# A change to a kernel

A Trainium2 kernel in raw Bass. Each change is traced through the code before it is run; then its result is given, and at the end why.

## The inputs

From the reference program:

~~~python
D_MODEL = 1024
BATCH = 1
SEQ = 256
DEPTH = 1
CHUNK = 64
EPS = 1e-6
GLA_HEADS = 4
GLA_DK = 128
GLA_DV = 128
GLA_LOWRANK = 16
GLA_TAU = 16.0
GLA_QK = GLA_HEADS * GLA_DK
GLA_V = GLA_HEADS * GLA_DV
SGU_GROUPS = 4
SGU_GROUP_DIM = 128
SGU_BLOCK = 128
SGU_W = SGU_GROUPS * SGU_GROUP_DIM
PEER_HEADS = 8
PEER_DKEY = 256
PEER_NKEYS = 128
PEER_TOPK = 16
PEER_EXPERTS = PEER_NKEYS * PEER_NKEYS
PEER_TOKEN_BLOCK = 128
IN_COLS = (GLA_QK, GLA_QK, GLA_V, GLA_V, GLA_LOWRANK, SGU_W, SGU_W, D_MODEL, D_MODEL)
IN_WIDTH = sum(IN_COLS)
ATTN_HEADS = 8
ATTN_QK_DIM = 32
ATTN_V_DIM = 2 * ATTN_QK_DIM
ATTN_WIDTH = ATTN_HEADS * ATTN_V_DIM
Q_BLOCK = 128
SSM_HEADS = 16
SSM_HEAD_DIM = 64
SSM_WIDTH = SSM_HEADS * SSM_HEAD_DIM
SSM_GROUPS = 2
SSM_HEADS_PER_GROUP = SSM_HEADS // SSM_GROUPS
SSM_STATE = 128
CONV_WIDTH = 4
CHUNK_2 = 128
MIX_WIDTH = ATTN_WIDTH + SSM_WIDTH
D_FF = 2816
Q_COLS = ATTN_HEADS * 2 * ATTN_QK_DIM
K_COLS = ATTN_HEADS * 2 * ATTN_QK_DIM
def setup_inputs(seed=0):
    out = dict(first_inputs(seed))
    for name, value in second_inputs(seed + 1).items():
        if name != "x":
            out[name + "_2"] = value
    return out
def setup_inputs(seed=0):
    import zlib
    import numpy as np
    out = dict(_drawn_inputs(seed))
    spreads = {}
    factors = {'gla_norm_g': 7.925,
     'sgu_ln_g': 11.824,
     'sgu_ln_b': 11.82,
     'sgu_b': 8.311,
     'lambda_q1_2': 8.0,
     'lambda_k1_2': 6.248,
     'lambda_k2_2': 45.925,
     'attn_subln_g_2': 3.068,
     'conv_b_2': 3.429,
     'ffn2_post_g_2': 3.571,
     'norm2_g': 2.829}
    for name, (base, spread) in spreads.items():
        noise = np.random.default_rng([zlib.crc32(name.encode()), seed]).standard_normal(out[name].shape)
        drawn = base * np.exp(spread * noise) if base else spread * noise
        out[name] = __import__('jax').numpy.asarray(drawn.astype(out[name].dtype))
    for name, factor in factors.items():
        out[name] = (out[name] * factor).astype(out[name].dtype)
    return out
~~~

## The kernel

This version passes the check below. Parts that the changes do not touch are left out, as marked.

~~~python
import math
from contextlib import ExitStack
import concourse.bass as bass
from concourse import mybir
P = 128
T, D = 256, 1024
NT, NK = T // P, D // P
RING = 3
PART = 1024
ITEM = 2 * PART
NBUF = 3
EPS = 1e-6
GLA_H, GLA_TAU, CH = 4, 16.0, 64
LOWR = 16
PEER_H, TOPK, NKEYS = 8, 16, 128
ONES = 8
# ... lines 17 to 21 left out
AT_H, AT_D, AT_V = 8, 32, 64
LAMBDA_INIT = 0.8 - 0.6 * math.exp(0.0)
SSM_H, SSM_G, SSM_P = 16, 2, 64
XC = 12
CONVW = 4
# ... lines 27 to 33 stand in the diff
MIX0 = FFA0 + FFI
RAW2 = MIX0 + 2 * 8
FFB0 = RAW2 + 2 * 3
ITEMS = FFB0 + FFI
S_WA, S_WB, S_WO, S_WQ, S_EXP = (4 * n for n in (10, 11, 12, 14, 18))
FIRST, BESIDE = 34, 32
EARLY = FIRST + BESIDE
S_G = S_EXP + FIRST
S_PRE = S_EXP + EARLY
S_LATE = S_EXP + 2 * EARLY
# ... lines 44 to 50 stand in the diff
COLS = {}
_at = 0
# ... lines 53 to 68 left out
def _use(*names_who):
    for name, who in names_who:
        USE_PART[name] = _parts - 1
        MAIN.append((name, who))
def _by_feature(a, b, wa, wb):
    _part(), _part(main=a), _use((a, wa)), _part(), _part(main=b), _use((b, wb))
# ... lines 75 to 120 left out
def _feed_forward(base, last):
# ... lines 122 to 125 left out
    _use(*[(f"{last}{i}", "dve") for i in range(4)])
assert _parts == S_FFA
# ... lines 128 to 143 stand in the diff
assert _parts == S_FFB
FFB_COUNT = _counted
# ... lines 146 to 156 left out
ITEM_SLOT = [ring_of(i, RING, I_G, I_PRE) for i in range(ITEMS)]
SPARE_BUF, SPARE_SLOT = (S_G + 2) % NBUF, (I_G + 2) % RING
# ... lines 159 to 168 stand in the diff
    _n += _k
STREAMS = {"n1": (0, "norm1"), "ya": (0, "gla"), "yb": (4, None), "mg": (0, None), "n2": (0, "norm2"),
           "ffa": (0, "ffa"), "mix": (0, "mix"), "ssm": (0, "ssm"), "ffb": (0, "ffb")}
STREAM_AT, _n = {}, 0
for _name, _k in TSTAGES:
# ... lines 174 to 180 stand in the diff
            row_ln, row_post, row_small, row_lam, out):
# ... lines 182 to 185 left out
    AX = mybir.AxisListType.X
# ... lines 187 to 189 left out
    with ctx:
        def sb(name, shape, dt=f32):
            return ctx.enter_context(nc.sbuf_tensor(name, shape, dt))
        def sem(name):
            return ctx.enter_context(nc.semaphore(name))
# ... lines 195 to 198 left out
        X = sb("X", [P, NT, D])
        XT = sb("XT", [P, NK, 2, T], f32r)
        XTh, XTl = XT[:, :, 0, :], XT[:, :, 1, :]
        HAh, HAl = sb("HAh", [P, 2, T], f32r), sb("HAl", [P, 2, T], f32r)
        sel = sb("sel", [P, 3, T])
        i1T, i2T, gT = sel[:, 0], sel[:, 1], sel[:, 2]
        ident = sb("ident", [P, P])
# ... lines 206 to 232 left out
        cut = Cut()
        XN = cut(NT, D)
# ... lines 235 to 241 left out
        cut = Cut(QP_AT)
        QP = cut(16, T)
        cut = Cut(CONST_AT)
# ... lines 245 to 251 left out
        cut = Cut(TAIL_AT)
        XB1 = cut(NK * T // 2).bitcast(bf16).rearrange("p (k t) -> p k t", k=NK)
        WB1 = cut(NBUF * PART // 2).bitcast(bf16).rearrange("p (b n) -> p b n", b=NBUF)
        IOTA = cut(P)
        cut = Cut(EARLY * T)
# ... lines 257 to 264 left out
        cut = Cut(EARLY * T)
# ... lines 266 to 273 left out
        cut = Cut()
        XN2 = cut(NT, D)
        XRAW = cut(XC, T + CONVW - 1)
        XBC = cut(XC, T)
# ... lines 278 to 284 stand in the diff
        YOFF = cut(D)
        BM = cut(2, P)
        CB = cut(4, P)
        MLE, MGT = cut(P), cut(P)
        DB = cut(384)
        WD = cut(NK, SSM_H)
        DT, DU, AD = cut(NT, SSM_H), cut(NT, SSM_H), cut(NT, SSM_H)
        ECUM = cut(3, SSM_H)
        SMALL = cut(3, SSM_H)
        LAM = cut(4, AT_D)
        LS = cut(8)
        AMAX, ASUM = cut(16, 2), cut(16, 2)
        PG = cut(D)
# ... lines 298 to 315 stand in the diff
        ONE1 = [t[:, SPARE_BUF].rearrange("p (j c) -> p j c", j=ONES) for t in (whi, wlo)]
        ONE2 = raw[:, SPARE_SLOT].rearrange("p (b j c) -> p b j c", b=2, j=ONES)
        slot_ready = [sem(f"slot_ready{s}") for s in range(RING)]
        part_hi, part_lo, part_used = sem("part_hi"), sem("part_lo"), sem("part_used")
        raw_used, xt_hi, xt_lo, xt_b = sem("raw_used"), sem("xt_hi"), sem("xt_lo"), sem("xt_b")
# ... lines 321 to 323 left out
        pool_const, pool_const2 = sem("pool_const"), sem("pool_const2")
        dve_step, act_step, dve_hidden = sem("dve_step"), sem("act_step"), sem("dve_hidden")
        main_done = sem("main_done")
        main_read = {"act": sem("main_read_act"), "dve": sem("main_read_dve")}
        t_done = sem("t_done")
        t_read = [sem("t_read_0"), sem("t_read_1")]
# ... lines 330 to 334 left out
        ya_ready, vn_ready, yb_ready, merged, masked = (sem("ya_ready"), sem("vn_ready"), sem("yb_ready"),
                                                        sem("merged"), sem("masked"))
        top_shift, top_exp, sel_ready = sem("top_shift"), sem("top_exp"), sem("sel_ready")
        hot_ready, one_ready, one_scaled = sem("hot_ready"), sem("one_ready"), sem("one_scaled")
        beside_ones, beside_done = sem("beside_ones"), sem("beside_done")
        gate_mm, gate_out, gate_mul = sem("gate_mm"), sem("gate_out"), sem("gate_mul")
        h_sum, gate_sum = sem("h_sum"), sem("gate_sum")
        h_done, gelu_done, a_ready, a_used = sem("h_done"), sem("gelu_done"), sem("a_ready"), sem("a_used")
# ... lines 343 to 349 stand in the diff
                                                      sem("xds_ready"))
        w_ready, ssm_gated, ssm_sq, ssm_y = sem("w_ready"), sem("ssm_gated"), sem("ssm_sq"), sem("ssm_y")
        def bank(name):
            return ps[:, MAIN_AT[name] % 4]
        def claim(pe, name):
            i = MAIN_AT[name] - 4
            if i >= 0:
                who = MAIN[i][1]
                pe.wait_ge(main_read[who], reads_upto(i, who))
        def read_out(eng, name):
            i = MAIN_AT[name]
            who = MAIN[i][1]
            eng.wait_ge(main_read[who], reads_upto(i, who))
# ... lines 363 to 365 left out
        def t_bank(stage, j):
            return ps[:, 6 + (T_AT[stage] + j) % 2]
        def t_claim(pe, stage, j):
            i = T_AT[stage] + j - 2
            if i >= 0:
                t_read_wait(pe, i)
# ... lines 372 to 381 left out
        def t_read_all(eng, stage, pairs):
            last = T_AT[stage] + pairs - 1
            for i in ((last, last - 1) if pairs > 1 else (last,)):
                t_read_wait(eng, i)
        def t_mine(who, stage, pairs):
            return [j for j in range(pairs) if (T_AT[stage] + j) % 2 == who]
# ... lines 388 to 391 left out
        def buf(p):
            return PART_BUF[p]
# ... lines 394 to 403 left out
        def round_part(act, p):
            wait_loaded(act, item_of(p))
            if p >= NBUF:
# ... lines 407 to 420 stand in the diff
            eng.tensor_tensor(low_weights(p), half(item_of(p), p % 2), whi[:, buf(p), :].bitcast(f32),
                              ALU.subtract).then_inc(part_lo, 1)
# ... lines 423 to 475 left out
        def _(pool):
# ... lines 477 to 512 left out
            pool.affine_select(out=MLE, in_=MLE, compare_op=ALU.is_ge, fill=0.0, base=0,
                               pattern=[[1, P]], channel_multiplier=-1).then_inc(pool_const2, 1)
            pool.affine_select(out=MGT, in_=MGT, compare_op=ALU.is_gt, fill=0.0, base=0,
                               pattern=[[-1, P]], channel_multiplier=1).then_inc(pool_const2, 1)
            pool.affine_select(out=DB[:, 0:P], in_=DB[:, 0:P], compare_op=ALU.is_ge, fill=-1e32, base=0,
# ... lines 518 to 526 stand in the diff
                pool.tensor_tensor(TA[c], MGT.unsqueeze(1).broadcast_to([P, SSM_H, P]),
                                   AD[:, c, :].unsqueeze(2).broadcast_to([P, SSM_H, P]), ALU.mult)\
                    .then_inc(ta_ready, 1)
            t_read_all(pool, "xs", 4)
            for c in range(2):
                xs = XS[:, c, :].rearrange("p (h n) -> p h n", h=SSM_H)
# ... lines 533 to 536 left out
            for c in range(2):
                xs = XS[:, c, :].rearrange("p (h n) -> p h n", h=SSM_H)
# ... lines 539 to 556 stand in the diff
                            pe.wait_ge(norm_out, 2 * norm + n // 2 + 1)
                        last = pe.transpose(t_bank(stage, j)[:, P * q:P * q + P], s, ident[:, :])
                    last.then_inc(t_done, 1)
            def tiles(src, n):
                return [src[:, tt, P * k:P * k + P] for k in range(n) for tt in range(NT)]
            def products(out, stationary, moving, w_moving, start, stop):
                (xh, xl, x3), (wh, wl) = (stationary, moving) if w_moving else (moving, stationary)
                for n, (w, x) in enumerate(((wh, xh), (wh, xl), (wl, x3))):
                    last = pe.matmul(out, x if w_moving else w, w if w_moving else x, start=start and n == 0,
                                     stop=stop and n == 2)
                return last
            chunks_of = [None]
            def chunk_in(k):
                stage = chunks_of[0]
                if stage and k % 2 == 0:
                    n = STREAM_AT[stage] + (k - STREAMS[stage][0]) // 2 + 1
                    pe.wait_ge(xt_lo, n)
                    if stage in B_STREAMS:
                        pe.wait_ge(xt_b, B_STREAMS[stage] + (k - STREAMS[stage][0]) // 2 + 1)
                if stage and k + 1 == STREAMS[stage][0] + 2 * dict(TSTAGES)[stage]:
                    chunks_of[0] = None
# ... lines 578 to 636 left out
            def by_feature(names, p):
                for c in range(2 * len(names)):
                    if c % 2 == 0:
                        claim(pe, names[c // 2])
                    pe.wait_ge(part_lo, p + c + 1)
                    u_part(bank(names[c // 2])[:, T * (c % 2):T * (c % 2) + T], p + c)\
                        .then_inc(main_done if c % 2 else part_used, 1)
# ... lines 644 to 730 left out
            transposes("yb", tiles(SU, 4))
# ... lines 732 to 738 stand in the diff
            transposes("n2", tiles(XN, NK), norm=1)
# ... lines 740 to 864 left out
            transposes("ffa", tiles(XN2, NK), norm=2)
            new_stream("ffa")
            feed_forward(S_FFA, 0, [f"fa{i}" for i in range(4)])
            transposes("mix", tiles(XN2, NK), norm=3)
# ... lines 869 to 913 stand in the diff
                for q in range(4):
                    claim(pe, f"ss{4 * c + q}")
                    for j in range(4):
                        last = pe.matmul(bank(f"ss{4 * c + q}")[:, P * j:P * j + P], TA[c][:, 4 * q + j, :], MLE,
# ... lines 918 to 926 stand in the diff
                for g in range(2):
                    name = f"yd{2 * c + g}"
                    claim(pe, name)
                    for j in range(8):
                        h = 8 * g + j
                        last = pe.matmul(bank(name)[:, SSM_P * j:SSM_P * j + SSM_P], W[c][:, h, :],
# ... lines 933 to 943 stand in the diff
                pe.matmul(bank(f"yo{g}"), XBC[:, 10 + g, P:T], SSTATE[:, g, :], start=True,
                          stop=True).then_inc(main_done, 1)
# ... lines 946 to 955 left out
            transposes("att", tiles(AOUT, 4))
# ... lines 957 to 960 left out
            transposes("ssm", tiles(XS, NK))
            new_stream("ssm")
            wide_panel(names, S_WM, range(NK), start=False)
            transposes("ffb", tiles(XN2, NK), norm=4)
# ... lines 965 to 967 left out
        def _(act):
            steps = [0]
            parts = [0]
            def split_to(p):
                for q in range(parts[0], p + 1):
# ... lines 973 to 979 stand in the diff
                split_to(limit(USE_PART[name]))
                act.wait_ge(main_done, MAIN_AT[name] + 1)
                return bank(name)
            def after(name):
                split_to(limit(USE_PART[name]))
                read_out(act, name)
            def turned_pair(stage, j):
                split_to(limit(T_PART[stage]))
                act.wait_ge(t_done, T_AT[stage] + j + 1)
            def link(ins):
                steps[0] += 1
                ins.then_inc(act_step, 1)
                act.wait_ge(act_step, steps[0])
            def read_done(ins):
                ins.then_inc(main_read["act"], 1)
# ... lines 995 to 1206 left out
            norm_stats(4, *products_of("fa"))
# ... lines 1208 to 1256 stand in the diff
                for q in range(4):
                    b = take(f"ss{4 * c + q}")
# ... lines 1259 to 1272 stand in the diff
                    c = slice(512 * g, 512 * g + 512)
                    last = act.activation(SSQ[:, tt, c], XS[:, tt, c], ACT.Square,
                                          accum_out=hst[:, 3 % 2, 0, 2 * tt + g:2 * tt + g + 1])
# ... lines 1276 to 1288 left out
        def _(dve):
            steps = [0]
            parts = [0]
            def split_to(p):
                for q in range(parts[0], p + 1):
                    if not pooled(q):
# ... lines 1295 to 1301 stand in the diff
                split_to(limit(USE_PART[name]))
                dve.wait_ge(main_done, MAIN_AT[name] + 1)
                return bank(name)
            def after(name):
                split_to(limit(USE_PART[name]))
                read_out(dve, name)
            def turned_pair(stage, j):
                split_to(limit(T_PART[stage]))
                dve.wait_ge(t_done, T_AT[stage] + j + 1)
            def link(ins):
                steps[0] += 1
                ins.then_inc(dve_step, 1)
                dve.wait_ge(dve_step, steps[0])
            def read_done(ins):
                ins.then_inc(main_read["dve"], 1)
# ... lines 1317 to 1369 left out
            def stream_lo(stage):
                c0, gain = STREAMS[stage]
                for j in range(dict(TSTAGES)[stage]):
                    turned_pair(stage, j)
                    dve.wait_ge(xt_hi, STREAM_AT[stage] + j + 1)
                    for q in range(2):
                        k = 2 * j + q
                        last = dve.scalar_tensor_tensor(XTl[:, c0 + k, :], t_bank(stage, j)[:, T * q:T * q + T],
                                                        col(gain, k) if gain else 1.0,
# ... lines 1379 to 1387 stand in the diff
                link(dve.tensor_copy(hi, w))
                dve.tensor_tensor(lo, w, hi.bitcast(f32), ALU.subtract).then_inc(small_split, 1)
# ... lines 1390 to 1421 left out
            for n in range(4):
# ... lines 1423 to 1425 left out
                else:
                    for h in range(GLA_H):
                        c = 2 * (GLA_H * (n // 2) + h) + n % 2
                        ins = dve.scalar_tensor_tensor(ST[:, n, h, :], ST[:, n - 1, h, :], DEC[:, c:c + 1],
# ... lines 1430 to 1464 left out
            for tt in range(NT):
                b = take(f"mx{tt}")
                for g in range(4):
                    ins = dve.scalar_tensor_tensor(SU[:, tt, P * g:P * g + P], b[:, P * g:P * g + P],
# ... lines 1469 to 1516 left out
            for h in range(PEER_H):
# ... lines 1518 to 1521 left out
                for tt in range(NT):
                    ins = dve.tensor_tensor(CAND[:, tt, h, :].rearrange("p (a b) -> p a b", a=TOPK),
# ... lines 1524 to 1732 left out
            stream_lo("ffa")
# ... lines 1734 to 1740 stand in the diff
            pre_norm(5, XN2)
# ... lines 1742 to 1755 stand in the diff
                                           ALU.mult, ALU.mult)
            ins.then_inc(ad_ready, 1)
# ... lines 1758 to 1846 stand in the diff
                b = take(f"yd{i}")
                y = XS[:, c, 512 * g:512 * g + 512]
# ... lines 1849 to 1855 stand in the diff
                read_done(dve.tensor_tensor(YOFF[:, 512 * g:512 * g + 512].rearrange("p (h n) -> p h n", h=8),
# ... lines 1857 to 1859 left out
            dve.tensor_tensor(XS[:, 1, :], XS[:, 1, :], Z[:, 1, :], ALU.mult).then_inc(ssm_gated, 1)
# ... lines 1861 to 1882 left out
def kernel(**inputs):
# ... lines 1884 to 1887 left out
    def items(parts):
        return parts.reshape(-1, 2, P, PART).transpose(0, 2, 1, 3).reshape(-1, P, ITEM)
# ... lines 1890 to 1900 left out
    p1 = [(feat if n == "q" else tok)(w_in[:, c:c + 512]) for n, c in at1.items()]
# ... lines 1902 to 1908 left out
    def ffn(n):
# ... lines 1910 to 1912 left out
        steps = np.concatenate([gu[1:], down[:-1]], axis=1).reshape(-1, P, PART)
# ... lines 1914 to 1920 stand in the diff
        features(a["ffn1_pre_g_2"][0], 8), features(a["mix_pre_g_2"][0], 8), features(a["ffn2_pre_g_2"][0], 8),
# ... lines 1922 to 1946 left out
~~~

## The check

Each version is built for the chip and then run in the instruction-level simulator with its race detector on. The run must end, and the outputs must be finite and agree with the reference within bounds. A version can fail by a data race, a semaphore race, a deadlock, NaN or inf, wrong values, a read of memory that it has not written, or a refusal by the build. The simulator fills memory that was never written with NaN and refuses most reads of bytes that still belong to an earlier tile.

## Change 1, to the kernel above

~~~diff
--- before.py
+++ after.py
@@ -27,7 +27,7 @@
 NORM_PARTS = [2, 2, 2, 2, 4, 2, 4, 2, 4]
 PANELS1 = ["q", "k", "v", "r", "su", "sv", "ga0", "ga1", "gb0", "gb1", "wa", "wb", "wo0", "wo1",
            "wq0", "wq1", "wq2", "wq3"]
-PANELS2 = ["aq", "ak", "av", "xbc0", "xbc1", "xbc2", "z0", "z1", "wm0", "wm1", "wm2"]
+PANELS2 = ["xbc0", "xbc1", "xbc2", "aq", "ak", "av", "z0", "z1", "wm0", "wm1", "wm2"]
 EXP0 = 2 * len(PANELS1)
 FFA0 = EXP0 + P
 FFI = 3 * NF // 2
@@ -44,7 +44,7 @@
 UN = 2 * NBUF
 S_FFA = S_EXP + 2 * P
 S_MIX = S_FFA + 3 * NF
-S_XB, S_ZZ = S_MIX + 12, S_MIX + 24
+S_XB, S_AQ, S_AK, S_AV, S_ZZ = (S_MIX + 4 * n for n in (0, 3, 4, 5, 6))
 S_WM = S_MIX + 32
 S_FFB = S_WM + 8
 S_END = S_FFB + 3 * NF
@@ -128,16 +128,17 @@
 FFA_COUNT = _counted
 _feed_forward(0, "fa")
 _use(("dt", "dve"))
+for _j in range(3):
+    _by_feature(f"xb{2 * _j}", f"xb{2 * _j + 1}", "act", "act")
+_use(("cum", "act"), *[(f"ss{i}", "act") for i in range(4)])
 _by_feature("aq0", "aq1", "dve", "dve")
+_use(("cb", "dve"), *[(f"ss{i}", "act") for i in range(4, 8)])
 _by_feature("ak0", "ak1", "dve", "dve")
+_use(*[(f"at{i}", "dve") for i in range(16)])
 _by_token("av0", "av1", "act")
-_use(*[(f"at{i}", "dve") for i in range(16)])
-for _j in range(3):
-    _by_feature(f"xb{2 * _j}", f"xb{2 * _j + 1}", "act", "dve")
 _by_token("zz0", "zz1", "act")
 _by_token("zz2", "zz3", "act")
-_use(("cum", "act"), ("cb", "dve"), *[(f"ss{i}", "act") for i in range(8)],
-     *[(f"yd{i}", "dve") for i in range(4)], ("st0", "act"), ("st1", "act"), ("yo0", "dve"), ("yo1", "dve"),
+_use(*[(f"yd{i}", "dve") for i in range(4)], ("st0", "act"), ("st1", "act"), ("yo0", "dve"), ("yo1", "dve"),
      ("ao0", "dve"), ("ao1", "dve"))
 assert _parts == S_WM
 _wide("wm", 8)
@@ -159,10 +160,10 @@
 def before_in(ring, n):
     return next((m for m in range(n - 1, -1, -1) if ring[m] == ring[n]), None)
 T_PART = {"n1": -1, "ya": S_WA - 1, "yb": S_WA + 3, "mg": S_WO - 1, "n2": S_WQ - 1, "idx": S_G - 2,
-          "ffa": S_FFA - 1, "mix": S_MIX - 1, "xs": S_WM - 1, "bm": S_WM - 1, "pt": S_WM - 1, "att": S_WM - 1,
+          "ffa": S_FFA - 1, "mix": S_MIX - 1, "dtt": S_MIX + 1, "xs": S_AQ - 1, "bm": S_AQ - 1, "pt": S_WM - 1, "att": S_WM - 1,
           "ssm": S_WM, "ffb": S_FFB - 1}
 TSTAGES = [("n1", 4), ("ya", 2), ("yb", 2), ("mg", 4), ("n2", 4), ("idx", 2), ("ffa", 4), ("mix", 4),
-           ("xs", 4), ("bm", 1), ("pt", 6), ("att", 2), ("ssm", 4), ("ffb", 4)]
+           ("dtt", 1), ("xs", 4), ("bm", 1), ("pt", 6), ("att", 2), ("ssm", 4), ("ffb", 4)]
 T_AT, _n = {}, 0
 for _name, _k in TSTAGES:
     T_AT[_name] = _n
@@ -174,7 +175,7 @@
     if _name in STREAMS:
         STREAM_AT[_name] = _n
         _n += _k
-B_STREAMS = {"n2": 0, "mix": 4}
+B_STREAMS = {"n2": 0}
 def reads_upto(i, who):
     return sum(1 for _, e in MAIN[:i + 1] if e == who)
 def program(nc, x, panels1, experts, ffa, panels2, ffb, cols, conv_cols, w_low, w_gate_up, w_sgu, k12, w_dt,
@@ -278,7 +279,6 @@
         Z = cut(NT, D)
         AQ, AK = cut(4, T), cut(4, T)
         AV = cut(NT, 512)
-        XS_AT = cut.at
         XS, XD = cut(NT, D), cut(NT, D)
         PR = cut(4, 4, 384)
         AOUT = cut(NT, 512)
@@ -298,18 +298,15 @@
         SSTATE = cut(2, 512)
         TA0 = cut(SSM_H, P)
         CONV = cut(XC, CONVW + 1)
-        cut = Cut(XS_AT)
-        XB2 = cut(NK * T // 2).bitcast(bf16).rearrange("p (k t) -> p k t", k=NK)
-        WB2 = cut(NBUF * PART // 2).bitcast(bf16).rearrange("p (b n) -> p b n", b=NBUF)
+        DTT = cut(T)
         prf = PR.rearrange("p a b c -> p (a b c)")
         AT = Cut(2048)(24, P)
         at_aout = 2048 + XC * (T + CONVW - 1) + XC * T + 2048 + 2048 + 1024 + 4096 + 6144
         TA = [TA0, Cut(at_aout)(SSM_H, P)]
-        W = [XN2.rearrange("p a b -> p (a b)").rearrange("p (h s) -> p h s", h=SSM_H),
-             prf[:, 0:2048].rearrange("p (h s) -> p h s", h=SSM_H)]
-        XDS = prf[:, 2048:3072]
+        W = [XN2.rearrange("p a b -> p (a b)").rearrange("p (h s) -> p h s", h=SSM_H), TA0]
+        XDS = Cut(2048)(D)
         ASQ = prf[:, 3072:4096].rearrange("p (t n) -> p t n", t=NT)
-        SSQ = prf[:, 4096:6144].rearrange("p (t n) -> p t n", t=NT)
+        SSQ = Z
         MIXA = AQ
         HID, HAf = sel[:, 0:2], sel[:, 2]
         FG = XBC.rearrange("p c t -> p (c t)")[:, 0:D]
@@ -343,7 +340,7 @@
         small_split = sem("small_split")
         gu_done, silu_done, fa_ready, fa_used = sem("gu_done"), sem("silu_done"), sem("fa_ready"), sem("fa_used")
         dt_abs, dt_ln, ad_ready = sem("dt_abs"), sem("dt_ln"), sem("ad_ready")
-        conv_out, conv_silu = sem("conv_out"), sem("conv_silu")
+        xraw_in, conv_out, conv_silu = sem("xraw_in"), sem("conv_out"), sem("conv_silu")
         lam_sum, lam_exp = sem("lam_sum"), sem("lam_exp")
         att_max, att_exp, att_a, att_y = sem("att_max"), sem("att_exp"), sem("att_a"), sem("att_y")
         ta_ready, xd_ready, xskip_ready, xds_ready = (sem("ta_ready"), sem("xd_ready"), sem("xskip_ready"),
@@ -407,14 +404,14 @@
                 wait_part_used(act, before_in(PART_BUF, p))
             act.activation(whi[:, buf(p), :], half(item_of(p), p % 2), ACT.Copy).then_inc(part_hi, 1)
         def pooled(p):
-            return S_WQ <= p < S_G or S_ZZ <= p < S_WM
+            return S_WQ <= p < S_G
         def low_weights(p):
             if pooled(p):
-                return (WB1 if p < S_FFA else WB2)[:, buf(p), :]
+                return WB1[:, buf(p), :]
             return wlo[:, buf(p), :]
         def third_acts(p):
             if pooled(p):
-                return XB1 if p < S_FFA else XB2
+                return XB1
             return XTh
         def rest_part(eng, p):
             eng.wait_ge(part_hi, p + 1)
@@ -518,9 +515,6 @@
                                pattern=[[-1, P]], channel_multiplier=1).then_inc(pool_const2, 1)
             pool.affine_select(out=DB[:, P:384], in_=DB[:, P:384], compare_op=ALU.is_ge, fill=-1e32, base=P,
                                pattern=[[-1, T]], channel_multiplier=1).then_inc(pool_const2, 1)
-            pool.wait_ge(part_lo, S_ZZ)
-            for p in range(S_ZZ, S_WM):
-                rest_part(pool, p)
             pool.wait_ge(pool_const2, 9)
             pool.wait_ge(ad_ready, 1)
             for c in range(2):
@@ -539,18 +533,17 @@
                 pool.tensor_tensor(xs, xs, SMALL[:, 2, :].unsqueeze(2).broadcast_to([P, SSM_H, SSM_P]), ALU.mult)\
                     .then_inc(xskip_ready, 1)
             read_out(pool, "cum")
-            pool.wait_ge(t_done, T_AT["pt"] + 6)
             pool.tensor_tensor(XDS.rearrange("p (h n) -> p h n", h=SSM_H),
                                XD[:, 0, :].rearrange("p (h n) -> p h n", h=SSM_H),
                                ECUM[:, 2, :].unsqueeze(2).broadcast_to([P, SSM_H, SSM_P]), ALU.mult)\
                 .then_inc(xds_ready, 1)
         @block.tensor
         def _(pe):
-            def transposes(stage, srcs, norm=None, by_half=None):
+            def transposes(stage, srcs, norm=None, waits=None):
                 for j in range((len(srcs) + 3) // 4):
                     t_claim(pe, stage, j)
-                    if by_half is not None and j % 2 == 0:
-                        pe.wait_ge(by_half, j + 2)
+                    if waits is not None:
+                        pe.wait_ge(*waits(j))
                     four = list(enumerate(srcs[4 * j:4 * j + 4]))
                     for n, (q, s) in enumerate(four[0::2] + four[1::2]):
                         if norm is not None and j == 0 and n in (0, 2):
@@ -732,7 +725,7 @@
             claim_all(pb)
             new_stream("yb")
             wide_panel(pb, S_WB, range(4, 8), order=BY_HALF)
-            transposes("mg", tiles(XN, NK), by_half=merged)
+            transposes("mg", tiles(XN, NK), waits=lambda j: (merged, 2 + j // 2 * 2))
             new_stream("mg")
             by_token(["ho0", "ho1"], S_WO)
             by_token(["ho2", "ho3"], S_WO + 4)
@@ -869,45 +862,30 @@
             new_stream("mix")
             pe.wait_ge(small_split, 2)
             claim(pe, "dt")
+            for k in range(NK):
+                chunk_in(k)
+                c = slice(SSM_H * k, SSM_H * k + P)
+                last = products(bank("dt")[:, 0:T], (HAh[:, 0, c], HAl[:, 0, c]),
+                                (XTh[:, k], XTl[:, k], XTh[:, k]), False, k == 0, k == NK - 1)
+            last.then_inc(main_done, 1)
+            by_feature(["xb0"], S_XB)
+            read_out(pe, "dt")
+            t_claim(pe, "dtt", 0)
             for tt in range(NT):
-                t = slice(P * tt, P * tt + P)
-                for k in range(NK):
-                    chunk_in(k)
-                    c = slice(SSM_H * k, SSM_H * k + SSM_H)
-                    last = products(bank("dt")[:, SSM_H * tt:SSM_H * tt + SSM_H],
-                                    (XTh[:, k, t], XTl[:, k, t], XTh[:, k, t]), (HAh[:, 0, c], HAl[:, 0, c]), True,
-                                    k == 0, k == NK - 1)
-            last.then_inc(main_done, 1)
-            by_feature(["aq0", "aq1"], S_MIX)
-            by_feature(["ak0", "ak1"], S_MIX + 4)
-            by_token(["av0", "av1"], S_MIX + 8)
-            read_out(pe, "ak1")
-            for i in range(16):
-                r, g = i // 4, i % 4
-                claim(pe, f"at{i}")
-                rows = slice(AT_D * g, AT_D * g + AT_D)
-                pe.matmul(bank(f"at{i}")[:, 0:P], AQ[rows, r, 0:P], AK[rows, r, 0:P], start=True, stop=True)
-                pe.matmul(bank(f"at{i}")[:, P:384], AQ[rows, r, P:T], AK[rows, r, :], start=True,
-                          stop=True).then_inc(main_done, 1)
-            for j in range(3):
-                by_feature([f"xb{2 * j}", f"xb{2 * j + 1}"], S_XB + 4 * j)
-            for j in range(2):
-                by_token([f"zz{2 * j}", f"zz{2 * j + 1}"], S_ZZ + 4 * j)
-            pe.wait_ge(conv_silu, 2)
-            transposes("xs", [XBC[:, k, P * tt:P * tt + P] for k in range(8) for tt in range(NT)])
+                last = pe.transpose(t_bank("dtt", 0)[:, SSM_H * tt:SSM_H * tt + SSM_H],
+                                    DTT[0:SSM_H, P * tt:P * tt + P], ident[0:SSM_H, 0:SSM_H])
+            last.then_inc(t_done, 1)
+            for j in range(1, 6):
+                by_feature([f"xb{j}"], S_XB + 2 * j)
+            transposes("xs", [XBC[:, k, P * tt:P * tt + P] for k in range(8) for tt in range(NT)],
+                       waits=lambda j: (conv_silu, j + 1))
+            pe.wait_ge(conv_silu, 5)
             transposes("bm", [XBC[:, 8 + g, 0:P] for g in range(2)])
             pe.wait_ge(ad_ready, 1)
             pe.wait_ge(pool_const2, 9)
             claim(pe, "cum")
             for n, (m, c) in enumerate(((MLE, 0), (MLE, 1), (MGT, 0))):
                 last = pe.matmul(bank("cum")[:, SSM_H * n:SSM_H * n + SSM_H], m, AD[:, c, :], start=True, stop=True)
-            last.then_inc(main_done, 1)
-            claim(pe, "cb")
-            for c in range(2):
-                for g in range(2):
-                    last = pe.matmul(bank("cb")[:, P * (2 * c + g):P * (2 * c + g) + P],
-                                     XBC[:, 8 + g, P * c:P * c + P], XBC[:, 10 + g, P * c:P * c + P], start=True,
-                                     stop=True)
             last.then_inc(main_done, 1)
             def between_tokens(c):
                 pe.wait_ge(ta_ready, c + 1)
@@ -918,9 +896,28 @@
                                          start=True, stop=True)
                     last.then_inc(main_done, 1)
             between_tokens(0)
-            pe.wait_ge(att_a, 1)
-            transposes("pt", [PR[:, h // 2, 2 * (h % 2), P * j:P * j + P] for h in range(AT_H) for j in range(3)])
+            by_feature(["aq0", "aq1"], S_AQ)
+            pe.wait_ge(conv_silu, 6)
+            claim(pe, "cb")
+            for c in range(2):
+                for g in range(2):
+                    last = pe.matmul(bank("cb")[:, P * (2 * c + g):P * (2 * c + g) + P],
+                                     XBC[:, 8 + g, P * c:P * c + P], XBC[:, 10 + g, P * c:P * c + P], start=True,
+                                     stop=True)
+            last.then_inc(main_done, 1)
             between_tokens(1)
+            by_feature(["ak0", "ak1"], S_AK)
+            read_out(pe, "ak1")
+            for i in range(16):
+                r, g = i // 4, i % 4
+                claim(pe, f"at{i}")
+                rows = slice(AT_D * g, AT_D * g + AT_D)
+                pe.matmul(bank(f"at{i}")[:, 0:P], AQ[rows, r, 0:P], AK[rows, r, 0:P], start=True, stop=True)
+                pe.matmul(bank(f"at{i}")[:, P:384], AQ[rows, r, P:T], AK[rows, r, :], start=True,
+                          stop=True).then_inc(main_done, 1)
+            by_token(["av0", "av1"], S_AV)
+            for j in range(2):
+                by_token([f"zz{2 * j}", f"zz{2 * j + 1}"], S_ZZ + 4 * j)
             pe.wait_ge(xd_ready, 2)
             for c in range(2):
                 pe.wait_ge(w_ready, 2 * c + 2)
@@ -933,11 +930,12 @@
                                          XD[:, c, SSM_P * h:SSM_P * h + SSM_P], start=True, stop=True)
                     last.then_inc(main_done, 1)
             pe.wait_ge(xds_ready, 1)
-            t_read_all(pe, "bm", 1)
             for g in range(2):
                 claim(pe, f"st{g}")
                 pe.matmul(bank(f"st{g}"), BM[:, g, :], XDS[:, 512 * g:512 * g + 512], start=True,
                           stop=True).then_inc(main_done, 1)
+            transposes("pt", [PR[:, h // 2, 2 * (h % 2), P * j:P * j + P] for h in range(AT_H) for j in range(3)],
+                       waits=lambda j: (att_a, (4 * j + 3) // 6 + 1))
             read_out(pe, "st1")
             for g in range(2):
                 claim(pe, f"yo{g}")
@@ -973,7 +971,7 @@
                     round_part(act, q)
                 parts[0] = max(parts[0], p + 1)
             def limit(p):
-                for end in (S_PRE, S_WM, S_END):
+                for end in (S_PRE, S_END):
                     if p < end:
                         return min(p + 2, end - 1)
             def take(name):
@@ -1208,49 +1206,44 @@
             norm_stats(5, tiles, [lambda: act.wait_ge(x_half, 2), lambda: act.wait_ge(x_new, 4)])
             act.dma_start(PG, row_post[2:3, :].broadcast_to([P, D])).then_inc(post_in, 16)
             stream_hi("mix")
-            act.wait_ge(dt_abs, 1)
-            link(act.activation(DU, DU, ACT.Exp, scale=-1.0))
-            act.activation(DU, DU, ACT.Ln, bias=1.0)
-            act.activation(SMALL[:, 1, :], SMALL[:, 1, :], ACT.Exp).then_inc(dt_ln, 1)
-            act.wait_ge(lam_sum, 1)
-            act.activation(LS[:, 2:4], LS[:, 0:2], ACT.Exp).then_inc(lam_exp, 1)
-            for tt in range(NT):
-                b = take(f"av{tt}")
-                read_done(act.activation(AV[:, tt, :], b, ACT.Copy))
-            split_to(S_XB + 3)
-            act.wait_ge(att_max, 1)
-            for i in range(16):
-                if i % 3 == 2:
-                    split_to(min(parts[0], S_XB + 7))
-                r, g = i // 4, i % 4
-                for tt, seg in enumerate((slice(0, P), slice(P, 384))):
-                    last = act.activation(PR[:, r, g, seg], PR[:, r, g, seg], ACT.Exp, bias=AMAX[:, i, tt:tt + 1],
-                                          accum_out=ASUM[:, i, tt:tt + 1])
-            last.then_inc(att_exp, 1)
-            act.wait_ge(pool_const2, 3)
-            for i in range(0, 6, 2):
-                b = take(f"xb{i}")
-                read_done(act.activation(XRAW[:, 2 * i:2 * i + 2, CONVW - 1:], b.rearrange("p (c t) -> p c t", c=2),
-                                         ACT.Copy))
-            for j in range(2):
-                for tt in range(NT):
-                    b = take(f"zz{2 * j + tt}")
-                    read_done(act.activation(Z[:, tt, 512 * j:512 * j + 512], b, ACT.Silu))
-            act.wait_ge(conv_out, 1)
-            act.activation(XBC[:, 0:8, :], XBC[:, 0:8, :], ACT.Silu).then_inc(conv_silu, 1)
-            act.wait_ge(conv_out, 2)
-            act.activation(XBC[:, 8:12, :], XBC[:, 8:12, :], ACT.Silu).then_inc(conv_silu, 1)
+            def conv_first(j):
+                b = take(f"xb{j}")
+                act.activation(XRAW[:, 2 * j:2 * j + 2, CONVW - 1:], b.rearrange("p (c t) -> p c t", c=2), ACT.Copy)\
+                   .then_inc(xraw_in, 1)
+                for q in range(2):
+                    c = 2 * j + q
+                    last = act.activation(XBC[:, c, :], b[:, T * q:T * q + T], ACT.Identity,
+                                          scale=CONV[:, c, CONVW - 1:CONVW], bias=CONV[:, c, CONVW:CONVW + 1])
+                read_done(last)
+            def conv_act(j):
+                act.wait_ge(conv_out, j + 1)
+                act.activation(XBC[:, 2 * j:2 * j + 2, :], XBC[:, 2 * j:2 * j + 2, :], ACT.Silu).then_inc(conv_silu, 1)
             def to_tokens(j):
                 turned_pair("xs", j)
                 b = t_bank("xs", j).rearrange("p (k t n) -> p t k n", k=2, t=NT)
                 dst = XS[:, :, T * j:T * j + T].rearrange("p t (k n) -> p t k n", k=2)
-                act.activation(dst, b, ACT.Copy).then_inc(t_read[1], 1)
-            for j in t_mine(1, "xs", 4):
-                to_tokens(j)
-            for j in t_mine(1, "bm", 1):
-                turned_pair("bm", 0)
-                act.activation(BM, t_bank("bm", 0)[:, 0:2 * P].rearrange("p (g n) -> p g n", g=2), ACT.Copy)\
-                   .then_inc(t_read[1], 1)
+                act.activation(dst, b, ACT.Copy).then_inc(t_read[(T_AT["xs"] + j) % 2], 1)
+            act.wait_ge(pool_const2, 3)
+            conv_first(0)
+            act.wait_ge(dt_abs, 1)
+            link(act.activation(DU, DU, ACT.Exp, scale=-1.0))
+            act.activation(SMALL[:, 1, :], SMALL[:, 1, :], ACT.Exp)
+            act.wait_ge(lam_sum, 1)
+            act.activation(LS[:, 2:4], LS[:, 0:2], ACT.Exp).then_inc(lam_exp, 1)
+            act.activation(DU, DU, ACT.Ln, bias=1.0).then_inc(dt_ln, 1)
+            conv_first(1)
+            for j in range(2, 6):
+                conv_first(j)
+                conv_act(j - 2)
+            to_tokens(0)
+            to_tokens(1)
+            conv_act(4)
+            to_tokens(2)
+            to_tokens(3)
+            conv_act(5)
+            turned_pair("bm", 0)
+            act.activation(BM, t_bank("bm", 0)[:, 0:2 * P].rearrange("p (g n) -> p g n", g=2), ACT.Copy)\
+               .then_inc(t_read[T_AT["bm"] % 2], 1)
             b = take("cum")
             read_done(act.activation(ECUM, b[:, 0:3 * SSM_H].rearrange("p (a h) -> p a h", a=3), ACT.Exp))
             def decays(c):
@@ -1259,14 +1252,32 @@
                     read_done(act.activation(W[c][:, 4 * q:4 * q + 4, :], b.rearrange("p (j l) -> p j l", j=4),
                                              ACT.Exp))
             decays(0)
+            decays(1)
+            for r in range(4):
+                if r == 0:
+                    split_to(S_AV + 1)
+                act.wait_ge(att_max, r + 1)
+                for i in range(4 * r, 4 * r + 4):
+                    g = i % 4
+                    for tt, seg in enumerate((slice(0, P), slice(P, 384))):
+                        last = act.activation(PR[:, r, g, seg], PR[:, r, g, seg], ACT.Exp, bias=AMAX[:, i, tt:tt + 1],
+                                              accum_out=ASUM[:, i, tt:tt + 1])
+                last.then_inc(att_exp, 1)
+                split_to(S_AV + r + 1)
+            for tt in range(NT):
+                b = take(f"av{tt}")
+                read_done(act.activation(AV[:, tt, :], b, ACT.Copy))
+            for j in range(2):
+                for tt in range(NT):
+                    b = take(f"zz{2 * j + tt}")
+                    read_done(act.activation(Z[:, tt, 512 * j:512 * j + 512], b, ACT.Silu))
+            for g in range(2):
+                b = take(f"st{g}")
+                read_done(act.activation(SSTATE[:, g, :], b, ACT.Copy))
             for j in t_mine(1, "pt", 6):
                 turned_pair("pt", j)
                 act.activation(AT[:, 4 * j:4 * j + 4, :], t_bank("pt", j).rearrange("p (a q) -> p a q", a=4),
                                ACT.Copy).then_inc(t_read[1], 1)
-            decays(1)
-            for g in range(2):
-                b = take(f"st{g}")
-                read_done(act.activation(SSTATE[:, g, :], b, ACT.Copy))
             for tt in range(NT):
                 act.wait_ge(ssm_gated, tt + 1)
                 for g in range(2):
@@ -1295,7 +1306,7 @@
                         rest_part(dve, q)
                 parts[0] = max(parts[0], p + 1)
             def limit(p):
-                for end in (S_PRE, S_WM, S_END):
+                for end in (S_PRE, S_END):
                     if p < end:
                         return min(p + 2, end - 1)
             def take(name):
@@ -1379,9 +1390,8 @@
                                                         XTh[:, c0 + k, :].bitcast(f32), ALU.mult, ALU.subtract)
                     last.then_inc(xt_lo, 1)
                     if stage in B_STREAMS:
-                        xb = XB1 if stage == "n2" else XB2
                         k = c0 + 2 * j
-                        dve.tensor_copy(xb[:, k:k + 2, :], XTh[:, k:k + 2, :].bitcast(f32)).then_inc(xt_b, 1)
+                        dve.tensor_copy(XB1[:, k:k + 2, :], XTh[:, k:k + 2, :].bitcast(f32)).then_inc(xt_b, 1)
             def small_parts(src, n):
                 w = src.rearrange("p k c -> p (k c)").unsqueeze(1).broadcast_to([P, n, P])
                 hi, lo = (part[:, 0, 0:P * n].rearrange("p (a c) -> p a c", a=n) for part in (HAh, HAl))
@@ -1734,7 +1744,7 @@
             feed_forward(S_FFA, 0)
             dve.wait_ge(mix_in, 16 * 4)
             dve.wait_ge(fa_used, NF - 1)
-            small_parts(WD, 1)
+            small_parts(WD, 2)
             post_norm(4, [f"fa{i}" for i in range(4)], 0.5, 1)
             dve.wait_ge(x_half, 2)
             dve.wait_ge(x_new, 4)
@@ -1742,14 +1752,27 @@
             stream_lo("mix")
             dve.wait_ge(mix_in, 16 * 4)
             b = take("dt")
-            read_done(dve.tensor_tensor(DT, b[:, 0:2 * SSM_H].rearrange("p (t h) -> p t h", t=NT),
-                                        SMALL[:, 0, :].unsqueeze(1).broadcast_to([P, NT, SSM_H]), ALU.add))
-            after("dt")
+            read_done(dve.tensor_copy(DTT[0:SSM_H, :], b[0:SSM_H, 0:T]))
+            turned_pair("dtt", 0)
+            link(dve.tensor_tensor(DT, t_bank("dtt", 0)[:, 0:2 * SSM_H].rearrange("p (t h) -> p t h", t=NT),
+                                   SMALL[:, 0, :].unsqueeze(1).broadcast_to([P, NT, SSM_H]), ALU.add))
+            dve.sem_inc(t_read[T_AT["dtt"] % 2], 1)
             dve.scalar_tensor_tensor(DU, DT, -1.0, DT, ALU.mult, ALU.max).then_inc(dt_abs, 1)
             link(dve.tensor_scalar(DT, DT, 0.0, None, ALU.max))
             lam = LAM.rearrange("p (a b) n -> p a b n", a=2)
             link(dve.tensor_tensor(lam[:, :, 0, :], lam[:, :, 0, :], lam[:, :, 1, :], ALU.mult))
             dve.tensor_reduce(LS[:, 0:2], lam[:, :, 0, :], AX, ALU.add).then_inc(lam_sum, 1)
+            def conv(j):
+                after(f"xb{j}")
+                for w in range(CONVW - 1):
+                    for c in range(2 * j, 2 * j + 2):
+                        ins = dve.scalar_tensor_tensor(XBC[:, c, :], XRAW[:, c, w:w + T], CONV[:, c, w:w + 1],
+                                                       XBC[:, c, :], ALU.mult, ALU.add)
+                    if w < CONVW - 2:
+                        link(ins)
+                ins.then_inc(conv_out, 1)
+            dve.wait_ge(pool_const2, 3)
+            conv(0)
             dve.wait_ge(dt_ln, 1)
             link(dve.tensor_tensor(DT, DT, DU, ALU.add))
             ins = dve.scalar_tensor_tensor(AD, DT, -1.0, SMALL[:, 1, :].unsqueeze(1).broadcast_to([P, NT, SSM_H]),
@@ -1758,89 +1781,62 @@
             dve.wait_ge(lam_exp, 1)
             link(dve.tensor_tensor(LS[:, 4:5], LS[:, 3:4], LS[:, 2:3], ALU.subtract))
             link(dve.tensor_scalar(LS[:, 5:6], LS[:, 4:5], -LAMBDA_INIT, None, ALU.add))
-            for name, dst, scale in (("aq", AQ, float(AT_D) ** -0.5), ("ak", AK, 1.0)):
+            for j in range(1, 6):
+                conv(j)
+            def heads(name, dst, scale):
                 for j in range(2):
                     b = take(f"{name}{j}")
                     read_done(dve.tensor_scalar(dst[:, 2 * j:2 * j + 2, :], b.rearrange("p (c t) -> p c t", c=2),
                                                 scale, None, ALU.mult))
-            dve.wait_ge(pool_const2, 9)
-            for i in range(16):
-                r, g = i // 4, i % 4
-                h = 2 * r + g // 2
-                b = take(f"at{i}")
-                read_done(dve.scalar_tensor_tensor(PR[:, r, g, :], DB, 2.0 ** (-8.0 * (h + 1) / AT_H), b[:, 0:384],
-                                                   ALU.mult, ALU.add))
-            after("at15")
-            pr = PR.rearrange("p r g n -> p (r g) n")
-            dve.tensor_reduce(AMAX[:, :, 0], pr[:, :, 0:P], AX, ALU.max, negate=True)
-            split_to(S_XB + 2)
-            dve.tensor_reduce(AMAX[:, 0:8, 1], pr[:, 0:8, P:384], AX, ALU.max, negate=True)
-            split_to(S_XB + 3)
-            dve.tensor_reduce(AMAX[:, 8:16, 1], pr[:, 8:16, P:384], AX, ALU.max, negate=True).then_inc(att_max, 1)
-            def normalise():
-                dve.wait_ge(att_exp, 1)
-                link(dve.reciprocal(ASUM, ASUM))
-                second = ASUM.rearrange("p (h b) t -> p h b t", b=2)[:, :, 1, :]
-                link(dve.tensor_scalar(second, second, LS[:, 5:6], None, ALU.mult))
-                segs = (slice(0, P), slice(P, 384))
-                split_to(S_XB + 10)
-                for i in range(1, 16, 2):
-                    for tt, seg in enumerate(segs):
-                        p2 = PR[:, i // 4, i % 4, seg]
-                        ins = dve.tensor_scalar(p2, p2, ASUM[:, i, tt:tt + 1], None, ALU.mult)
-                link(ins)
-                split_to(S_XB + 11)
-                for i in range(0, 16, 2):
-                    for tt, seg in enumerate(segs):
-                        p1 = PR[:, i // 4, i % 4, seg]
-                        ins = dve.scalar_tensor_tensor(p1, p1, ASUM[:, i, tt:tt + 1], PR[:, i // 4, i % 4 + 1, seg],
-                                                       ALU.mult, ALU.add)
-                ins.then_inc(att_a, 1)
-            dve.wait_ge(pool_const2, 3)
-            for i in range(1, 6, 2):
-                if i == 5:
-                    normalise()
-                b = take(f"xb{i}")
-                read_done(dve.tensor_copy(XRAW[:, 2 * i:2 * i + 2, CONVW - 1:], b.rearrange("p (c t) -> p c t", c=2)))
-            after("xb4")
-            after("xb5")
-            for c in range(XC):
-                ins = dve.tensor_scalar(XBC[:, c, :], XRAW[:, c, 0:T], CONV[:, c, 0:1], CONV[:, c, CONVW:CONVW + 1],
-                                        ALU.mult, ALU.add)
-            link(ins)
-            for w in range(1, CONVW):
-                for c in range(XC):
-                    ins = dve.scalar_tensor_tensor(XBC[:, c, :], XRAW[:, c, w:w + T], CONV[:, c, w:w + 1],
-                                                   XBC[:, c, :], ALU.mult, ALU.add)
-                    if w == CONVW - 1 and c in (7, XC - 1):
-                        ins.then_inc(conv_out, 1)
-                if w < CONVW - 1:
-                    link(ins)
-            for j in t_mine(0, "xs", 4):
-                turned_pair("xs", j)
-                b = t_bank("xs", j).rearrange("p (k t n) -> p t k n", k=2, t=NT)
-                dst = XS[:, :, T * j:T * j + T].rearrange("p t (k n) -> p t k n", k=2)
-                dve.tensor_copy(dst, b).then_inc(t_read[0], 1)
-            for j in t_mine(0, "bm", 1):
-                turned_pair("bm", 0)
-                dve.tensor_copy(BM, t_bank("bm", 0)[:, 0:2 * P].rearrange("p (g n) -> p g n", g=2))\
-                   .then_inc(t_read[0], 1)
-            b = take("cb")
-            read_done(dve.tensor_tensor(CB, b.rearrange("p (a l) -> p a l", a=4),
-                                        MLE.unsqueeze(1).broadcast_to([P, 4, P]), ALU.mult))
-            after("cb")
             def weights(c):
                 after(f"ss{4 * c + 3}")
                 for g in range(2):
                     w = W[c][:, 8 * g:8 * g + 8, :]
                     dve.tensor_tensor(w, w, CB[:, 2 * c + g, :].unsqueeze(1).broadcast_to([P, 8, P]), ALU.mult)\
                        .then_inc(w_ready, 1)
+            heads("aq", AQ, float(AT_D) ** -0.5)
+            dve.wait_ge(pool_const2, 9)
+            b = take("cb")
+            read_done(dve.tensor_tensor(CB, b.rearrange("p (a l) -> p a l", a=4),
+                                        MLE.unsqueeze(1).broadcast_to([P, 4, P]), ALU.mult))
+            after("cb")
             weights(0)
-            for j in t_mine(0, "pt", 6):
-                turned_pair("pt", j)
-                dve.tensor_copy(AT[:, 4 * j:4 * j + 4, :], t_bank("pt", j).rearrange("p (a q) -> p a q", a=4))\
-                   .then_inc(t_read[0], 1)
+            heads("ak", AK, 1.0)
             weights(1)
+            pr = PR.rearrange("p r g n -> p (r g) n")
+            for r in range(4):
+                for i in range(4 * r, 4 * r + 4):
+                    g = i % 4
+                    h = 2 * r + g // 2
+                    b = take(f"at{i}")
+                    read_done(dve.scalar_tensor_tensor(PR[:, r, g, :], DB, 2.0 ** (-8.0 * (h + 1) / AT_H), b[:, 0:384],
+                                                       ALU.mult, ALU.add))
+                after(f"at{4 * r + 3}")
+                four = slice(4 * r, 4 * r + 4)
+                dve.tensor_reduce(AMAX[:, four, 0], pr[:, four, 0:P], AX, ALU.max, negate=True)
+                dve.tensor_reduce(AMAX[:, four, 1], pr[:, four, P:384], AX, ALU.max, negate=True).then_inc(att_max, 1)
+            def normalise(r):
+                four = slice(4 * r, 4 * r + 4)
+                dve.wait_ge(att_exp, r + 1)
+                link(dve.reciprocal(ASUM[:, four, :], ASUM[:, four, :]))
+                second = ASUM[:, four, :].rearrange("p (h b) t -> p h b t", b=2)[:, :, 1, :]
+                link(dve.tensor_scalar(second, second, LS[:, 5:6], None, ALU.mult))
+                segs = (slice(0, P), slice(P, 384))
+                for i in (4 * r + 1, 4 * r + 3):
+                    for tt, seg in enumerate(segs):
+                        p2 = PR[:, r, i % 4, seg]
+                        ins = dve.tensor_scalar(p2, p2, ASUM[:, i, tt:tt + 1], None, ALU.mult)
+                link(ins)
+                for i in (4 * r, 4 * r + 2):
+                    for tt, seg in enumerate(segs):
+                        p1 = PR[:, r, i % 4, seg]
+                        ins = dve.scalar_tensor_tensor(p1, p1, ASUM[:, i, tt:tt + 1], PR[:, r, i % 4 + 1, seg],
+                                                       ALU.mult, ALU.add)
+                ins.then_inc(att_a, 1)
+            for r in range(4):
+                split_to(S_AV + 1 + r)
+                normalise(r)
+            take("yd0")
             dve.wait_ge(xskip_ready, 2)
             for i in range(4):
                 c, g = i // 2, i % 2
@@ -1849,7 +1845,12 @@
                 read_done(dve.tensor_tensor(y, y, b, ALU.add))
                 if i == 1:
                     after("yd1")
+                    after("zz3")
                     dve.tensor_tensor(XS[:, 0, :], XS[:, 0, :], Z[:, 0, :], ALU.mult).then_inc(ssm_gated, 1)
+            for j in t_mine(0, "pt", 6):
+                turned_pair("pt", j)
+                dve.tensor_copy(AT[:, 4 * j:4 * j + 4, :], t_bank("pt", j).rearrange("p (a q) -> p a q", a=4))\
+                   .then_inc(t_read[0], 1)
             for g in range(2):
                 b = take(f"yo{g}")
                 e = ECUM[:, 1, 8 * g:8 * g + 8].unsqueeze(2).broadcast_to([P, 8, SSM_P])
@@ -1914,7 +1915,7 @@
         return items(np.concatenate([gu[0], steps, down[-1]]))
     w2 = a["w_in_2"][0]
     at2 = {"aq": 0, "ak": 512, "av": 1024, "xbc0": 2560, "xbc1": 3072, "xbc2": 3584, "z0": 1536, "z1": 2048}
-    p2 = [(feat if n[0] in "xa" and n != "av" else tok)(w2[:, c:c + 512]) for n, c in at2.items()]
+    p2 = [(feat if n[0] in "xa" and n != "av" else tok)(w2[:, at2[n]:at2[n] + 512]) for n in PANELS2[:8]]
     p2 += [wide(a["w_out_2"][0][512 * j:512 * j + 512]) for j in range(3)]
     cols = np.concatenate([
         features(a["norm1_g"][0], 8), features(a["norm2_g"][0], 8), features(a["gla_norm_g"][0], 4),
~~~

### Trace

1. Hunks in order.
 - Panels and constants: xbc first, S_XB = S_MIX, S_AQ = +12, S_AK = +16, S_AV = +20, S_ZZ = +24. MAIN is reordered and xb reads all go to act. A transpose stage "dtt" is added; B_STREAMS loses "mix".
 - Memory: XB2/WB2 removed, DTT added, W[1] = TA0, XDS = Cut(2048), SSQ = Z.
 - pooled() loses zz; pool loses its rest_part loop and the "pt" wait.
 - PE: `waits` argument, dt with weights stationary, new order. ACT and DVE: conv split in six, attention in four rows, all xs/bm evacuation on ACT. Host: p2 follows PANELS2.

2. Order of MAIN against PE. MAIN: dt, xb0-5, cum, ss0-3, aq0-1, cb, ss4-7, ak0-1, at0-15, av0-1, zz0-3, yd0-3, st0-1, yo0-1, ao0-1. PE issues exactly these. ACT reads xb, cum, ss0-7, av, zz, st; DVE reads dt, aq, cb, ak, at, yd, yo, ao. Both agree with the counts in `reads_upto`. Host panels `PANELS2[:8]` look up `at2[n]`, so data and part numbers match.

3. dt product. `c = slice(SSM_H * k, SSM_H * k + P)`: k=0 gives 0..127, k=3 gives 48..175, k=7 gives 112..239. Are columns past 127 written? `small_parts(WD, 2)` writes 256 columns of slot 0 in HAh and HAl, each 256 wide. The first 16 stationary columns are WD block k, so output rows 0..15 are the heads. With w_moving False, `products` puts w stationary and x moving. The extra rows are finite and unread. Slot 0 was last used by feed-forward step 20, covered by `fa_used, NF - 1` if slots alternate by parity; those lines are left out.

4. dtt. DVE copies rows 0:16 into DTT with read_done; PE does `read_out(pe, "dt")`, then two transposes [16,128] to [128,16] with a 16x16 identity. T_AT: mix 22, dtt 26, xs 27, bm 31, pt 32, att 38. dtt uses bank 6. DVE adds under `link`, whose wait means completion, then `dve.sem_inc(t_read[0])`. A standalone increment does not itself signal completion of earlier engine work, as the Trainium skill's PSUM page warns, yet the link's wait precedes it.

5. Can t_read[0] be met by the wrong engine, since DVE (26), ACT (28, 30) and DVE (32, 34, 36) all increment it? PE claims 28 after 26 is read, 30 after 28, 32 after 30. Increments are chained. `t_read_wait` itself is left out.

6. conv. ACT writes XRAW, then XBC = b*CONV[3] + bias, and read_done sits on the last activation. DVE's `after(f"xb{j}")` waits on it; ACT is strict FIFO, so the XRAW write is also finished. xraw_in has no waiter, which is harmless. Taps 0, 1, 2 follow with link after 0 and 1, and `conv_out` on the last. XRAW offset 3 is x itself, so tap 3 is right. Pads: both engines wait `pool_const2, 3`.

7. ACT now reads CONV; where is its DMA wait? DVE waits `mix_in, 16 * 4` before small_parts, PE waits `small_split, 2` before dt, and ACT waits xb0's main_done. That chain covers CONV provided its DMA is among the four, which the earlier DVE reads under the same wait support; the DMA line is left out.

8. dt_ln. SMALL's Exp now precedes DU's Ln, whose increment is dt_ln. Both are complete then. DVE raises lam_sum before conv(0), ACT has finished conv_first(0) before waiting dt_abs: no cycle.

9. Part ring in xb (3 buffers). take(xb_j) rounds to S_XB+2j+3, needing S_XB+2j used. j=0: +3 needs +0, used by PE's xb0 before dtt; DVE has lo +1 by take("dt") and reaches +3 in turned_pair("dtt"). j=2: ACT rounds +7, needing +4 used; DVE gives lo +4, +5 in after("xb1"), after dt_ln and lam_exp, both already issued by ACT. j=5: +13 needs +10, lo from after("xb4"). Then conv_act(j-2) waits a conv that DVE reaches first. It advances.

10. xs: `(conv_silu, j + 1)`; pair j reads channels 2j, 2j+1, matching. xs2 needs read 27, done by to_tokens(0) before conv_act(4). bm waits 5 (channels 8, 9); cb waits 6 (10, 11).

11. Ring in aq/ak. take("ss4") rounds through S_AK+1, needing S_AQ+2 used. DVE's take("aq0") lowers S_AQ+3 once ACT has rounded it, and ACT rounds it before its next blocking need. ak: ACT's `split_to(S_AV + 1)` rounds S_AK+2, +3 first; S_AV+1 needs S_AK+2 used, with lo from take("ak0"). Closed.

12. Attention rows. ACT at r=2 rounds S_AV+3, needing S_AV used by PE after at15. DVE reads all sixteen at banks before any normalise, and lo S_AV, S_AV+1 exist, so PE gets there. r=3 rounds S_AV+4, needing S_AV+1. DVE's `split_to(S_AV + 1 + r)` follows the same steps. For zz, ACT's S_WM+1 needs S_WM-2 used while DVE splits in `take("yd0")`; PE's zz2/zz3 claims need av reads, already done.

13. Overlays. W[1] = TA0: ACT writes after main_done of ss4, issued after ss0-3, the last TA[0] readers. XDS (2048..3071) covers XRAW channels 0-3; pool waits cum's read, which ACT does after conv_act(5), hence after every conv. AT overwrites XDS only after a pt transpose, and PE issues st0/st1 before pt. SSQ over Z: `ssm_gated` tt+1 follows the product that reads Z[:, tt]; DVE's first read follows `after("zz3")`. TA[1] over AOUT/YOFF is read by ss4-7, long before yo.

14. Removed `t_read_all(pe, "bm", 1)`: is BM ready for st0? xds_ready comes from pool after cum's read, which ACT issues after the BM copy. It is ordered.

15. pt waits `(4 * j + 3) // 6 + 1`: 1, 2, 2, 3, 4, 4. j=1 covers sources 4..7, rows 0 and 1, needing 2. j=5 needs row 3, value 4. pt2 needs DVE's read of pt0, after the yd loop, whose matmuls precede pt. pt3 needs ACT's pt1, after st1. No cycle. The readers of "att" are left out.

16. Normalise: reciprocal, lambda factor, odd, then even heads, each linked; rows are disjoint from ACT's next Exp. AMAX's two reduces finish before att_max is seen.

17. DTT adds 1 KiB at the end of the cut; the area's bound is left out.

18. Weighing: no printed line gives a failure. The riskiest access is XDS over XRAW, closed by `read_out(pool, "cum")` after conv_act(5); next is the mixed t_read[0], closed by t_claim. The forecast is a pass, with residual risk in the unseen t_read_wait and the cut bound.

Verdict before the run: it passes the check (chance of passing: 77 in 100).

### Result

The version passed the check. It also gave the right result on a Trainium2 chip.

## Why change 1 passed

A near version deadlocked:

~~~text
DeadlockException: Deadlock detected!
simulate(): machine quiescent with 30 timeline(s) still parked — deadlock:
  core 0 I-360: parked on SemWait { wait: SyncWait { sync_type: semaphore, id: 106, ant_name: Some("raw_used"), wait_mode: sem_ge_imm, wait_value: Some(1), wait_reg: None }, receive_overhead_ns: 0 }
  core 0 I-4608: parked on SemWait { wait: SyncWait { sync_type: semaphore, id: 187, ant_name: Some("xds_ready"), wait_mode: sem_ge_imm, wait_value: Some(1), wait_reg: None }, receive_overhead_ns: 12 }
[cut]
~~~

From that version to this one:

~~~diff
--- before.py
+++ after.py
@@ -534,5 +534,4 @@
                     .then_inc(xskip_ready, 1)
             read_out(pool, "cum")
-            pool.wait_ge(t_done, T_AT["pt"] + 6)
             pool.tensor_tensor(XDS.rearrange("p (h n) -> p h n", h=SSM_H),
                                XD[:, 0, :].rearrange("p (h n) -> p h n", h=SSM_H),
~~~

The change moves the "pt" transposes on the tensor queue. Previously they came before the state matmuls. Now they follow `st0` and `st1`, which sit behind `pe.wait_ge(xds_ready, 1)`. The pool raises `xds_ready` when it writes XDS.

In the near version the pool still ran `pool.wait_ge(t_done, T_AT["pt"] + 6)` first. That count, 38, needs all six pt pairs. The tensor queue could issue none of them until `xds_ready` rose, so each waited for the other. The message shows I-4608 parked on `xds_ready` at 1, likely the tensor engine. The pool's own wait is in the cut part, and the `raw_used` entry is likely a consequence or a separate parked load. The code decides this, through program order on each queue.

Dropping the wait is sound because XDS has moved. It used to be `prf[:, 2048:3072]`, inside PR, which the transposes read. `XDS = Cut(2048)(D)` now covers XRAW channels 0 to 3. `read_out(pool, "cum")` orders that write after every conv tap, since ACT reads "cum" only after `conv_act(5)`, which waits for `conv_out` 6. AT reuses the same bytes, but each AT copy follows a pt transpose issued after both state matmuls. The Trainium skill's TensorE page says matmuls complete in program order.

The trace in hindsight. The forecast was right. Step 13 decided it: the XDS bytes, the "cum" read, and state matmuls before pt. The removed pool wait is only listed in step 1; no step says that keeping it would close a cycle with `xds_ready`, so that risk was closed only by implication. Step 15 tested other edges of pt.

Step 16 is loose: "odd, then even heads, each linked". There are three `link` calls, and the even products end in `ins.then_inc(att_a, 1)`; the tensor engine waits on that, so the conclusion stands.

The recounted T_AT values, part limits and pt thresholds (1, 2, 2, 3, 4, 4) hold. Steps 3, 5, 7, 15 and 17 leaned partly on left-out lines; the passing run and the right chip result settle their doubts for this version.

To carry over. When a change moves one engine's work behind a wait, check every wait that the signalling engine makes before that signal for work which now sits later on the first queue. When a buffer moves, list again which old waits its new bytes need.
